# A change to a kernel

A Trainium2 kernel in raw Bass. Each change is traced through the code before it is run; then its result is given, and at the end why.

## The inputs

From the reference program:

~~~python
D_MODEL = 1024
BATCH = 1
SEQ = 1024
DEPTH = 1
CTX_LEN = 256
GRID_W = 64
D_MIX = D_MODEL
D_LRU = D_MIX // 2
LRU_BLOCKS = 8
LRU_BLOCK_W = D_LRU // LRU_BLOCKS
CONV_W = 4
LRU_C = 8.0
GLA_HEADS = 4
D_GLA_V = D_MIX - D_LRU
D_GLA_K = D_GLA_V // 2
GLA_DK = D_GLA_K // GLA_HEADS
GLA_DV = D_GLA_V // GLA_HEADS
GATE_RANK = 16
GATE_TAU = 16.0
GLA_CHUNK = 64
N_EXPERTS = 32
TOP_K = 4
D_EXPERT = D_MODEL
SWIGLU_LIMIT = 7.0
SWIGLU_ALPHA = 1.702
MOE_BLOCK = 128
N_MOD = 6
DEEPNORM_ALPHA = (2.0 * DEPTH) ** 0.25
DEEPNORM_BETA = (8.0 * DEPTH) ** -0.25
LN_EPS = 1e-5
RMS_EPS = 1e-6
SPLIT_SIZES = (D_LRU, D_LRU, D_GLA_K, D_GLA_K, D_GLA_V, D_GLA_V, GATE_RANK)
D_IN = sum(SPLIT_SIZES)
SPLIT_POINTS = tuple(sum(SPLIT_SIZES[:i + 1]) for i in range(len(SPLIT_SIZES) - 1))
kernel_name = "hymba_rglru_gla_moe_dit_layer"
f32 = jnp.float32
~~~

The reference program's inputs, by name, type and shape:

~~~text
x: float32 [1, 1024, 1024]
c: float32 [1, 1024]
ctx: float32 [1, 256, 1024]
c_ctx: float32 [1024]
w_ada: float32 [1, 1024, 6144]
b_ada: float32 [1, 6144]
w_in: float32 [1, 1024, 2576]
conv_w: float32 [1, 4, 512]
conv_b: float32 [1, 512]
lru_wa: float32 [1, 2, 8, 64, 64]
lru_ba: float32 [1, 2, 512]
lru_wx: float32 [1, 2, 8, 64, 64]
lru_bx: float32 [1, 2, 512]
lru_lam: float32 [1, 2, 512]
gla_wa: float32 [1, 2, 16, 256]
gla_ba: float32 [1, 2, 256]
gla_norm_g: float32 [1, 512]
w_out: float32 [1, 1024, 1024]
ln1_g: float32 [1, 1024]
ln1_b: float32 [1, 1024]
w_router: float32 [1, 1024, 32]
b_router: float32 [1, 32]
w_gate: float32 [1, 32, 1024, 1024]
b_gate: float32 [1, 32, 1024]
w_up: float32 [1, 32, 1024, 1024]
b_up: float32 [1, 32, 1024]
w_down: float32 [1, 32, 1024, 1024]
b_down: float32 [1, 32, 1024]
ln2_g: float32 [1, 1024]
ln2_b: float32 [1, 1024]
~~~

## The kernel

This version passes the check below. Parts that the changes do not touch are left out, as marked.

~~~python
import math
from contextlib import ExitStack
import concourse.bass as bass
from concourse import mybir
ALU = mybir.AluOpType
ACT = mybir.ActivationFunctionType
AX_X = mybir.AxisListType.X
F32 = mybir.dt.float32
I32 = mybir.dt.int32
U32 = mybir.dt.uint32
P = 128
BANK = 512
ds = bass.ds
class Chain:
    def __init__(self, eng, sem):
        self.eng, self.sem, self.n = eng, sem, 0
    def link(self, ins):
        self.n += 1
        ins.then_inc(self.sem, 1)
        self.eng.wait_ge(self.sem, self.n)
def layer(nc, x, c, ctx, c_ctx, w_ada, b_ada, w_in, conv_w, conv_b, lru_wa, lru_ba, lru_wx, lru_bx,
          lru_lam, gla_wa, gla_ba, gla_norm_g, w_out, ln1_g, ln1_b, w_router, b_router, w_gate,
          b_gate, w_up, b_up, w_down, b_down, ln2_g, ln2_b, out):
    SEQ, D = x.shape[1], x.shape[2]
    CTX = ctx.shape[1]
    L = SEQ + CTX
    GRID_W = 64
    ROWS = SEQ // GRID_W
    KD = D // P
    NT, NTC = SEQ // P, CTX // P
    D_LRU = conv_w.shape[2]
    JL = D_LRU // P
    DK, DV = 64, 128
    HEADS = (D - D_LRU) // DV
    PAIRS = HEADS // 2
    RANK = gla_wa.shape[2]
    CH = 64
    NCH, NCHC = SEQ // CH, CTX // CH
    NE, TOPK = w_router.shape[2], 4
    ALPHA = 2.0 ** 0.25
    LN_EPS, RMS_EPS = 1e-5, 1e-6
    LIMIT, SWIGLU = 7.0, 1.702
    HT, QR = 64, 32
    QW = D // 4
    MAXJ = NE - 1 + SEQ * TOPK // P
    OUTER, INNER = 16, 4
    assert OUTER * INNER >= MAXJ + 1
    JOBS = OUTER * INNER
    JW = JOBS + 4
    GUP, DNP = 8, 4
    NC = 8
    J_TYP, J_ORD, J_E, J_FIRST, J_LIVE, J_NJ, J_STORED, J_THREE = range(8)
    TROWS = OUTER * INNER + 4
    NOTOKEN = 1 << 20
    segs_all = [(0, 512), (512, 1024), (1024, L)]
    segs_lat = segs_all[:2]
    h2_dram = nc.dram_tensor("h2_rows", [SEQ, D], F32).ap()
    acc_dram = nc.dram_tensor("stream_rows", [SEQ, D], F32).ap()
    tab_dram = nc.dram_tensor("job_table", [P, NC], I32).ap()
    ctxs = ExitStack()
    with ctxs:
        def sb(name, shape, dt=F32):
            return ctxs.enter_context(nc.sbuf_tensor(name, shape, dt))
        def sem(name):
            return ctxs.enter_context(nc.semaphore(name))
# ... lines 66 to 77 left out
        C_C, C_CTX, C_BADA, C_CONVW, C_CONVB = 0, 8, 16, 32, 48
        C_BA, C_BX, C_LAM, C_GBA, C_GN, NPAR = 52, 60, 68, 76, 80, 84
        AW = 45056
        arena = sb("arena", [P, AW])
        def reg(off, *shape):
            n = 1
            for s in shape:
                n *= s
            assert off + n <= AW
            v = arena[:, off:off + n]
            if len(shape) == 2:
                v = v.rearrange("p (a b) -> p a b", a=shape[0])
            if len(shape) == 3:
                v = v.rearrange("p (a b c) -> p a b c", a=shape[0], b=shape[1])
            if len(shape) == 4:
                v = v.rearrange("p (a b c d) -> p a b c d", a=shape[0], b=shape[1], c=shape[2])
            return v
        O_YT, O_XL, O_QT, O_KT, O_V, O_AL, O_U, O_L, O_W, O_Z = (
            0, 8192, 13312, 15360, 17920, 23040, 24320, 34560, 39680, 42752)
        YT = reg(O_YT, KD, SEQ)
        XL = reg(O_XL, JL, L)
        QT = reg(O_QT, PAIRS, SEQ)
        KT = reg(O_KT, PAIRS, L)
        V = reg(O_V, NT + NTC, HEADS * DV)
        AL = reg(O_AL, L)
        wada1 = [reg(off, 2, 4 * BANK) for off in (0, 4096, O_U, O_U + 4096)]
        AS = 2 * P
# ... lines 105 to 111 left out
        WRING = 3
# ... lines 113 to 122 left out
        NSLOT = 2 + NCH
# ... lines 124 to 128 left out
        O_X1 = 24576
# ... lines 130 to 138 left out
        O_RT = o
        o = O_X1 + 18432
        OH = reg(o, NT, TOPK, NE); o += 1024
# ... lines 142 to 184 left out
        CW = D // 4
        tok_g = reg(O_X1 + 18432, 4, JW).bitcast(I32)
        gidx = lw[:, 1808:1812].bitcast(U32)
        slots = masks[:, 0, :].bitcast(F32)
# ... lines 189 to 194 left out
        csil = sb("csil", [P, KD, 2])
        wa_sb = sb("wa_sb", [P, 2, 2 * P])
        decay = sb("decay", [P, 2, 2, NCH + NCHC])
        ssq, rr = par[:, C_BADA:C_BADA + 2 * NT], par[:, C_C:C_C + 2 * NT]
        ring = [reg(2048 * q, 2, D) for q in range(GUP + DNP)]
        o = O_X1 + 8192
        xg = reg(o, D); o += 1024
        xT = reg(o, KD, P); o += 1024
        gb = reg(o, D); o += 1024
        ub = reg(o, D); o += 1024
        sg = reg(o, D); o += 1024
        aT = reg(o, KD, P); o += 1024
        act_rows = reg(O_X1 + 19456, D)
        yb = reg(o, D); o += 1024
        ebias = reg(o, 3, D); o += 3072
        assert o <= AW
        xacc = reg(16384, 2, D)
        brow = adarow[0:1, 0:3, :].rearrange("p a b -> p (a b)")
        mod2 = ada1[:, :, :, :].rearrange("p a b c -> p (a b c)")[:, 0:2 * KD].rearrange("p (s k) -> p s k", s=2)
        fin = reg(0, NT, D)
        ln2r = reg(8192, 2, D)
        lnx = reg(10240, 2, D)
        EARLY = 4
        last_is = reg(O_X1 + 4096, EARLY, P)
        last_tok = lw[:, 620:621]
        psall = ctxs.enter_context(nc.psum_tensor("psall", [P, 8 * BANK], F32))
# ... lines 221 to 223 left out
        FULL = [(0, P, 0, 0, D)]
        HALF = [(HT * j, HT * j + HT, 0, BANK * j, BANK) for j in range(2)]
        QUARTER = [(QR * j, QR * j + QR, BANK, QW * j, QW) for j in range(4)]
        JOB_KINDS = {4: (FULL, 0, D), 3: (HALF + QUARTER, 0, BANK + QW), 2: (HALF, 0, BANK), 1: (QUARTER, BANK, BANK + QW)}
        QUARTER_AT = {1: 0, 3: HT}
# ... lines 229 to 261 left out
        x_scaled, x_stored = sem("x_scaled"), [sem("x_stored0"), sem("x_stored1")]
        iota_ready, top_exp_in, top_exp, tab_stored, tab_ready = (
            sem("iota_ready"), sem("top_exp_in"), sem("top_exp"), sem("tab_stored"), sem("tab_ready"))
        tab_col, moe_clear, mod_turned = sem("tab_col"), sem("moe_clear"), sem("mod_turned")
        y_biased, w_now = sem("y_biased"), sem("w_now")
        d_gu = [sem(f"d_gu{q}") for q in range(GUP)]
        d_dn = [sem(f"d_dn{q}") for q in range(DNP)]
        d_bias, d_bdn, bias_spread, bdn_spread = sem("d_bias"), sem("d_bdn"), sem("bias_spread"), sem("bdn_spread")
        gu_used, dn_used, gu_free = sem("gu_used"), sem("dn_used"), sem("gu_free")
        xg_ready, xT_ready = sem("xg_ready"), sem("xT_ready")
        g_biased, sg_ready, u_clipped, ug_ready, act_ready = (
            sem("g_biased"), sem("sg_ready"), sem("u_clipped"), sem("ug_ready"), sem("act_ready"))
        act_spread, aT_ready = sem("act_spread"), sem("aT_ready")
        y_dve, y_stored, yq_stored, yb_free = sem("y_dve"), sem("y_stored"), sem("yq_stored"), sem("yb_free")
        gidx_ready, sidx_ready = sem("gidx_ready"), sem("sidx_ready")
        d_fin = [sem(f"d_fin{t}") for t in range(NT)]
        d_ln2, ln2_scaled, fin_ready, fin_stored = (
            sem("d_ln2"), sem("ln2_scaled"), sem("fin_ready"), sem("fin_stored"))
        row_mid, row_sq = sem("row_mid"), sem("row_sq")
        JB = 5
        CQ, CK, CV = 2 * D_LRU, 2 * D_LRU + PAIRS * P, 2 * D_LRU + 2 * PAIRS * P
        CG = CV + HEADS * DV
        CA = CG + HEADS * DV
        jobs = []
        tiles = [("conv", j, j * P, P) for j in range(JL)]
# ... lines 287 to 291 left out
        for n, (kind, j, c0, w) in enumerate(tiles):
# ... lines 293 to 301 left out
        NPA, NPV = counts
# ... lines 303 to 317 left out
        last_tile = {n: i for i, (_, _, _, n) in enumerate(jobs) if n is not None}
        def arena_rev(ap, n):
            return ap[:, n - 1::-1]
        def uT_in(n):
            v = ps[4 + n % 4]
            return v[:, :].rearrange("p (r w) -> p r w", w=GRID_W) if n < 16 else v[:, 0:CTX]
        def uT_out(n):
            return colmajor(uT[:, n % 8, 0:SEQ], 8 * (n // 8), 8) if n < 16 else uT[:, n % 8, SEQ:L]
        def grid_half(ap, seg):
            w0, w1 = seg[0] // ROWS, seg[1] // ROWS
            return ap.rearrange("p (r w) -> p w r", w=GRID_W)[:, w0:w1, :]
        def grid_cols(ap, w0, w1):
            return ap.rearrange("p (r w) -> p w r", w=GRID_W)[:, w0:w1, :]
        def half(ap):
            return ap[:, :].rearrange("p (w r) -> p w r", r=ROWS)
        def colmajor(ap, r0, nr):
            return ap.rearrange("p (w r) -> p r w", r=ROWS)[:, r0:r0 + nr, :]
        order = [[NCH + i for i in range(NCHC)] + list(range(NCH)),
                 [NCH + NCHC - 1 - i for i in range(NCHC)] + list(range(NCH))[::-1]]
        def slot(n):
            return n % 2 if n < NCHC else 2 + n - NCHC
        NS = NCHC + NCH
        def settle(eng):
            eng.sem_inc(settled, 1)
        KEY_GROUPS = [(0, [(0, t) for t in range(4)]), (1, [(0, t) for t in range(4, 8)]),
                      (2, [(0, 8), (0, 9), (1, 8), (1, 9)]), (3, [(1, t) for t in range(4)]),
                      (0, [(1, t) for t in range(4, 8)])]
        STATE_GROUPS = [list(range(8)), list(range(8, 16)), list(range(16, NS - 1))]
        def state_at(pr, g, d, n):
            before_ = 2 * sum(len(m) for m in STATE_GROUPS[:g]) + d * len(STATE_GROUPS[g])
            return 2 * pr * (NS - 1) + before_ + STATE_GROUPS[g].index(n) + 1
        def chunked(ap):
            return ap.rearrange("p (a b i) -> p b a i", a=4, b=KD)
        def natural(ap):
            return ap.rearrange("p (b a i) -> p b a i", a=4, b=KD)
        def by_feature(ap):
            return ap.rearrange("p (i b) -> p b i", b=KD)
        def by_block(ap):
            return ap.rearrange("p (b i) -> p b i", b=KD)
        def o_at(T, h):
            return ps[4 + 2 * h + T // 4][:, (T % 4) * P:(T % 4 + 1) * P]
        def total(T):
            return psall[:, 2 * T * BANK:(2 * T + 2) * BANK] if T < EARLY else fin[:, T]
        block = ctxs.enter_context(nc.Block())
        @block.sync
        def _(sp):
            def rows(src, n):
                return src.rearrange("(a b) -> a b", b=P) if n else src
            at = [0]
            def param(ap, n):
                sp.dma_start(prow[at[0]:at[0] + n, :], ap).then_inc(d_par, 16)
                at[0] += n
            param(c[0].rearrange("(a b) -> a b", b=P), 8)
# ... lines 371 to 386 left out
            def proj_tile(n):
                _, _, c0, w = tiles[n]
                if n >= WRING:
                    sp.wait_ge(proj_done, last_tile[n - WRING] + 1)
                sp.dma_start(wring[n % WRING][:, :, 0:w], win_v[:, :, c0:c0 + w]).then_inc(d_win[n % WRING], 16)
            def ada_piece(i):
                if i:
                    sp.wait_ge(ada_summed, i)
                c0 = 2 * D + i * AS
                sp.dma_start(wada2, wada_v[:, :, c0:c0 + AS]).then_inc(d_adaw, 16)
# ... lines 397 to 429 left out
            def gu_pieces(e, u):
                for q in range(GUP):
                    if u is not None:
                        sp.wait_ge(gu_used, GUP * u + (q + 1))
                    w_v = (w_gate, w_up)[q % 2][0].rearrange("e (q c p) n -> e q p c n", c=2, p=P)[:, q // 2]
                    sp.dma_start(ring[q], w_v[ds(e, 1)].rearrange("a p c n -> p (a c) n")).then_inc(d_gu[q], 16)
# ... lines 436 to 455 left out
            def dn_pieces(e, u):
                for q in range(DNP):
                    sp.wait_ge(dn_used, DNP * u + (q + 1))
                    w_v = w_down[0].rearrange("e (p k) n -> e p k n", k=KD)[:, :, 2 * q:2 * q + 2]
                    sp.dma_start(ring[GUP + q], w_v[ds(e, 1)].rearrange("a p c n -> p (a c) n")).then_inc(d_dn[q], 16)
            def bias_rows(e):
                for g, b_v in enumerate((b_gate, b_up)):
                    sp.dma_start(brow[:, g * D:(g + 1) * D], b_v[0][ds(e, 1)]).then_inc(d_bias, 16)
            def down_row(e):
                sp.dma_start(brow[:, 2 * D:3 * D], b_down[0][ds(e, 1)]).then_inc(d_bdn, 16)
# ... lines 466 to 469 left out
            with sp.Fori(0, OUTER) as o4:
                live = sp.value_load(tab[0:1, ds(o4 * (INNER * NC) + J_LIVE, 1)], min_val=0, max_val=1)
                with sp.If(live > 0):
                    with sp.Fori(0, INNER) as i4:
                        u = o4 * INNER + i4
                        nxt = sp.value_load(tab[0:1, ds(u * NC + (2 * NC + J_FIRST), 1)], min_val=0, max_val=1)
                        with sp.If(nxt > 0):
                            e = sp.value_load(tab[0:1, ds(u * NC + (2 * NC + J_E), 1)], min_val=0, max_val=NE - 1)
                            spread = sp.value_load(tab[0:1, ds(u * NC + (NC + J_ORD), 1)], min_val=16, max_val=16 * NE)
                            sp.wait_ge(bias_spread, spread)
                            settle(sp)
                            bias_rows(e)
                            gu_pieces(e, u)
                        now = sp.value_load(tab[0:1, ds(u * NC + (NC + J_FIRST), 1)], min_val=0, max_val=1)
                        with sp.If(now > 0):
                            ed = sp.value_load(tab[0:1, ds(u * NC + (NC + J_E), 1)], min_val=0, max_val=NE - 1)
                            with sp.If(u > 0):
                                spread = sp.value_load(tab[0:1, ds(u * NC + J_ORD, 1)], min_val=16, max_val=16 * NE)
                                sp.wait_ge(bdn_spread, spread)
                                settle(sp)
                            down_row(ed)
# ... lines 491 to 540 left out
        def down(pe, kind, u, order_):
            pe.wait_ge(aT_ready, u + 1)
            pe.wait_ge(y_biased, u + 1)
            sweeps = {4: ("full",), 3: ("half", "quarter"), 2: ("half",), 1: ("quarter",)}[kind]
            for sweep in sweeps:
                for k in range(KD):
# ... lines 547 to 564 left out
                    if k % 2 and sweep == sweeps[-1]:
                        mm.then_inc(dn_used, 1)
        def by_kind(eng, t, what):
            with eng.If(t > 2):
                with eng.If(t > 3):
                    what(4)
                with eng.Else():
                    what(3)
                eng.nop()
            with eng.Else():
                with eng.If(t == 2):
                    what(2)
                with eng.If(t == 1):
                    what(1)
                eng.nop()
        def job_row(eng, regs, row):
            eng.reg_load(regs, tab[0:1, ds(row * NC, len(regs))])
        def typ_of(eng, reg):
            return eng.snap(reg, min_val=0, max_val=4)
        def ord_of(eng, reg, bounded):
            eng.reg_alu(bounded, reg, 16, ALU.max)
            return eng.snap(bounded, min_val=16, max_val=16 * NE)
        @block.tensor
        def _(pe):
# ... lines 589 to 599 left out
            def turn_ada():
                pe.wait_ge(arow1_ready, 4)
                for q in range(2 * KD):
                    j, m = q // 4, q % 4
                    r = slice(32 * j, 32 * j + 2)
                    mm = pe.transpose(ps[j][:, 2 * m:2 * m + 2], arow1[r, m * P:(m + 1) * P], ident[r, r])
                mm.then_inc(arow1_out, 1)
# ... lines 607 to 633 left out
            for what, i in plan:
# ... lines 635 to 647 left out
                if what == "ada":
# ... lines 649 to 652 left out
                    pe.wait_ge(ada_summed, i)
                    pe.wait_ge(lru_sig, min(3 * i + 3, 12 * JL))
                    pe.matmul(ps[7][:, CTX:CTX + AS], ones[:, :], ada_sum, start=True, stop=True).then_inc(ada2_mm, 1)
                if what == "z":
# ... lines 657 to 683 left out
            def turn_keys(pr):
                pe.wait_ge(qk_decayed, 4 * pr + 4)
                for g, (bank, group) in enumerate(KEY_GROUPS):
                    if g == 4:
                        pe.wait_ge(ke_ready, 5 * pr + 1)
                    for c, (d, t) in enumerate(group):
                        mm = pe.transpose(ps[bank][:, c * P:(c + 1) * P], gLA[:, d, t * P:(t + 1) * P], ident[:, :])
                    mm.then_inc(ke_turned, 1)
# ... lines 692 to 704 left out
            def scores(pr, T):
                if T >= 2:
                    pe.wait_ge(sc_ready, 2 * (NT * pr + T - 1))
                for d in range(2):
                    for h in range(2):
                        mm = pe.matmul(ps[2 * (T % 2) + h][:, d * P:(d + 1) * P],
                                       gK[pr][64 * h:64 * h + 64, d, T * P:(T + 1) * P],
                                       gQ[pr][64 * h:64 * h + 64, d, T * P:(T + 1) * P], start=True, stop=True)
                mm.then_inc(sc_mm, 1)
# ... lines 714 to 729 left out
            def mix(pr):
                pe.wait_ge(s_ready, 2 * (pr + 1) * (NS - 1))
                scores(pr, 0)
                for T in range(NT):
                    if T + 1 < NT:
                        scores(pr, T + 1)
                    outputs(pr, T)
            def turn_outputs(pr):
                for T in range(NT):
                    pe.wait_ge(on_act, NT * pr + 4 * (T // 4) + 4)
                    if pr:
                        pe.wait_ge(on_dve, 4 * (T // 4) + 4)
                    for h in range(2):
                        mm = pe.transpose(o_at(T, h), gN[:, T, h, :], ident[:, :])
                    mm.then_inc(on_turned, 1)
# ... lines 745 to 762 left out
            def ranks(T):
                pe.wait_ge(sel_ready, T + 1)
                if T:
                    pe.matmul(ps[7][:, T * NE:(T + 1) * NE], ones[:, :], Mc[:, T - 1, :], start=True, stop=False,
                              skip_group_check=True)
                pe.matmul(ps[7][:, T * NE:(T + 1) * NE], tri[:, :], Mx[:, T, :], start=(T == 0), stop=True,
                          skip_group_check=True).then_inc(rank_mm, 1)
            def out_lru(t):
                if t >= 2:
                    pe.wait_ge(y_gated, 2 * (t - 1))
                for s in range(2):
                    for k in range(JL):
                        pe.matmul(ps[2 * (t % 2) + s][:, :], YT[:, k, t * P:(t + 1) * P],
                                  wout[:, k, s * BANK:(s + 1) * BANK], start=(k == 0), stop=False)
            def out_gla(t):
                for s in range(2):
                    for k in range(JL, KD):
                        mm = pe.matmul(ps[2 * (t % 2) + s][:, :], YT[:, k, t * P:(t + 1) * P],
                                       wout[:, k, s * BANK:(s + 1) * BANK], start=False, stop=(k == KD - 1))
                    mm.then_inc(out_mm, 1)
            def turn_rows(T):
                pe.wait_ge(x1_ready, T + 1)
                if T >= 1:
                    pe.wait_ge(h2T_ready, 2 * T)
                for k in range(KD):
                    mm = pe.transpose(ps[4 + k // 4][:, (k % 4) * P:(k % 4 + 1) * P],
                                      X1[:, T, k * P:(k + 1) * P], ident[:, :])
                    if k % 4 == 3:
                        mm.then_inc(h2_turned, 1)
            def first_rows(T):
                pe.wait_ge(list_in, T + 1)
                pe.matmul(ps[0][:, 0:TOPK], first_is[:, T, :], id1[:, T, :], start=(T == 0), stop=(T == NT - 1),
                          skip_group_check=True).then_inc(list_mm, 1)
            def logits(T):
                if T == 0:
                    pe.wait_ge(d_rt, 32)
                pe.wait_ge(h2T_ready, 2 * T + 2)
                if T >= 1:
                    pe.wait_ge(sel_ready, T)
                for k in range(KD):
                    mm = pe.matmul(ps[6][:, 0:NE], h2T[:, k, :], wrt[:, k, :],
                                   start=(k == 0), stop=(k == KD - 1))
                mm.then_inc(logit_mm, 1)
                if T >= 1:
                    ranks(T - 1)
# ... lines 808 to 860 left out
            pe.wait_ge(tab_ready, 16)
            typ_p, ord_p, typ_c, ord_c, typ_n, ord_n, wait_p, wait_c = (
                pe.alloc_register(f"pe_{n}") for n in ("typ_p", "ord_p", "typ_c", "ord_c", "typ_n", "ord_n", "wait_p", "wait_c"))
            job_row(pe, [typ_p, ord_p], 1)
            job_row(pe, [typ_c, ord_c], 2)
            t0, o0 = typ_of(pe, typ_p), ord_of(pe, ord_p, wait_p)
            by_kind(pe, t0, lambda kind: gate_up(pe, kind, 0, o0, 0, KD // 2))
            job_lists()
            by_kind(pe, t0, lambda kind: gate_up(pe, kind, 0, o0, KD // 2, KD))
            with pe.Fori(0, OUTER) as o4:
                with pe.If(typ_of(pe, typ_p) + typ_of(pe, typ_c) > 0):
                    with pe.Fori(0, INNER) as i4:
                        u = o4 * INNER + i4 + 1
                        with pe.If(typ_of(pe, typ_p) + typ_of(pe, typ_c) > 0):
                            t, on_ = typ_of(pe, typ_c), ord_of(pe, ord_c, wait_c)
                            by_kind(pe, t, lambda kind: gate_up(pe, kind, u, on_, 0, KD))
                            tp, op_ = typ_of(pe, typ_p), ord_of(pe, ord_p, wait_p)
                            job_row(pe, [typ_n, ord_n], u + 2)
                            by_kind(pe, tp, lambda kind: down(pe, kind, u, op_))
# ... lines 880 to 883 left out
            def sum_rows(T, w, rows, first):
                for h in range(2):
                    mm = pe.matmul(ps[2 * T + h], w, rows[:, h * BANK:(h + 1) * BANK], start=first, stop=not first)
                return mm
# ... lines 888 to 897 left out
        def _(act):
# ... lines 899 to 904 left out
            for j in (0, 2):
                act.copy(arow1[32 * j:32 * j + 2, :], ps[1][32 * j:32 * j + 2, :]).then_inc(arow1_ready, 1)
            act.wait_ge(ada1_ready, 1)
            for n in range(0, 24, 2):
# ... lines 909 to 913 left out
            def logit_size(pr, d):
                n = 3 * (2 * pr + d)
                if pr:
                    act.wait_ge(qk_decayed, 4 * pr)
                gbias = par[:, C_GBA + d * PAIRS + pr:C_GBA + d * PAIRS + pr + 1]
                for b, (s0, s1) in enumerate(segs_all):
                    act.wait_ge(z_min, n + b + 1)
                    act.activation(gBC[d][:, s0:s1], ps[JB + b][:, 0:s1 - s0], ACT.Abs, bias=gbias).then_inc(z_abs, 1)
            def log_term(pr, d):
                n = 2 * pr + d
                act.wait_ge(z_abs, 3 * n + 3)
                act.activation(gBC[d], gBC[d], ACT.Exp, scale=-1.0).then_inc(z_log, 1)
                act.wait_ge(z_log, 2 * n + 1)
                act.activation(gBC[d], gBC[d], ACT.Ln, bias=1.0).then_inc(z_log, 1)
            def decays(pr, d):
                n = 2 * pr + d
                act.wait_ge(cum_step, 8 if pr else 2 * n + 2)
                act.activation(gQ[pr][:, d], gBC[d][:, 0:SEQ], ACT.Exp, scale=1.0 / 16).then_inc(eq_act, 1)
                act.activation(gK[pr][:, d], gBC[d][:, 0:SEQ], ACT.Exp, scale=-1.0 / 16).then_inc(eq_act, 1)
                act.wait_ge(ends_in, 2 * n + 2)
                act.activation(gLA[:, d], gLA[:, d], ACT.Exp, scale=1.0 / 16).then_inc(ends_exp, 1)
                act.activation(decay[:, pr, d], decay[:, pr, d], ACT.Exp, scale=1.0 / 16).then_inc(ends_exp, 1)
            act.wait_ge(cl_ready, 2)
            for what, i in plan:
# ... lines 938 to 971 left out
                else:
# ... lines 973 to 982 left out
                    elif by_act[i]:
                        act.wait_ge(proj_done, i + 1)
                        if kind == "v":
                            act.copy(V[:, j, :], src[:, :]).then_inc(proj_act, 1)
                        elif kind == "gate":
                            ng = 2 * j + seg[0] // BANK
# ... lines 989 to 994 left out
            def keys_out(pr):
                for g, (bank, group) in enumerate(KEY_GROUPS):
                    act.wait_ge(ke_turned, 5 * pr + g + 1)
                    if pr and g == 0:
                        act.wait_ge(s_ready, 2 * (NS - 1))
                    for d in sorted({d for d, _ in group}):
                        c = [i for i, (e, _) in enumerate(group) if e == d]
                        t = [group[i][1] for i in c]
                        mm = act.copy(gKT[:, d, t[0]:t[-1] + 1, :],
                                      ps[bank][:, c[0] * P:(c[-1] + 1) * P].rearrange("p (a b) -> p a b", b=P))
                    mm.then_inc(ke_ready, 1)
            def squares(pr, T):
                act.wait_ge(o_mm, NT * pr + 4 * (T // 4) + 4)
                if pr and T == 0:
                    act.wait_ge(rms_root, 1)
                    act.wait_ge(on_turned, NT)
                for h in range(2):
                    mm = act.activation(gN[:, T, h, :], o_at(T, h),
                                        ACT.Square, accum_out=ssq[:, 2 * T + h:2 * T + h + 1])
                mm.then_inc(ssq_ready, 1)
            def root(pr):
                act.wait_ge(ssq_ready, NT * (pr + 1))
                if pr:
                    act.wait_ge(rr_ready, pr)
                act.activation(ssq[:, :], ssq[:, :], ACT.Sqrt, scale=1.0 / DV, bias=eps_rms[:, :]).then_inc(rms_root, 1)
            def scaled(pr, T, h):
                return act.activation(gN[:, T, h, :], o_at(T, h),
                                      ACT.Copy, scale=rr[:, 2 * T + h:2 * T + h + 1])
# ... lines 1023 to 1044 left out
            def std(n):
                act.wait_ge(var_ready, n + 1)
                act.activation(small[:, 48:49], small[:, 13:14], ACT.Sqrt, bias=eps_ln[:, :]).then_inc(std_ready, 1)
            act.wait_ge(mod_turned, 1)
            act.copy(mod2, ps[6][:, 2 * NE:2 * NE + 4 * KD].rearrange("p (s k a) -> p s k a", s=2, a=2)[:, :, :, 0]).then_inc(ada1_ready, 1)
            std(0)
            for T in range(NT):
# ... lines 1052 to 1057 left out
                for b in range(2 if T + 1 < NT else 1):
                    act.wait_ge(h2_turned, 2 * T + b + 1)
                    if b == 0 and T:
                        act.wait_ge(logit_mm, T)
                    for k in range(4 * b, 4 * b + 4):
                        mm = act.activation(h2T[:, k, :], ps[4 + b][:, (k % 4) * P:(k % 4 + 1) * P], ACT.Identity,
                                            bias=mod2[:, 0, k:k + 1], scale=mod2[:, 1, k:k + 1])
                    mm.then_inc(h2T_ready, 1)
                if T + 1 < NT:
                    std(T + 1)
            act.wait_ge(top_exp_in, 1)
            act.activation(ev, ev, ACT.Exp).then_inc(top_exp, 1)
            def spread(u, kind):
                act.wait_ge(act_ready, u + 1)
                if kind == 1:
                    act.nop().then_inc(act_spread, 1)
                    return
                if kind == 4:
                    moves = [(t, a, QW * a) for t in range(4) for a in range(4)]
                else:
                    moves = [(t, 2 * j + h, QW * h) for t in range(2) for j in range(2) for h in range(2)]
                for t, a, c in moves:
                    of = QR * t + (0 if kind == 4 else HT * (a // 2))
                    mm = act.copy(by_block(act_rows[QR * a:QR * a + QR, QW * t:QW * t + QW]),
                                  by_feature(ub[of:of + QR, c:c + QW]))
                mm.then_inc(act_spread, 1)
            act.wait_ge(tab_ready, 16)
            typ_p, typ_c = (act.alloc_register(f"act_{n}") for n in ("typ_p", "typ_c"))
            act.reg_mov(typ_p, 0)
            job_row(act, [typ_c], 1)
            with act.Fori(0, OUTER) as o4:
                with act.If(typ_of(act, typ_p) + typ_of(act, typ_c) > 0):
                    with act.Fori(0, INNER) as i4:
                        u = o4 * INNER + i4
                        with act.If(typ_of(act, typ_p) > 0):
                            by_kind(act, typ_of(act, typ_p), lambda kind: spread(u, kind))
                            act.nop()
                        with act.If(typ_of(act, typ_c) > 0):
                            act.wait_ge(g_biased, u + 1)
                            act.activation(sg, gb, ACT.Sigmoid, scale=SWIGLU).then_inc(sg_ready, 1)
                        act.reg_mov(typ_p, typ_c)
                        job_row(act, [typ_c], u + 2)
                    act.nop()
            def row_total(T):
                if T < EARLY:
                    act.wait_ge(half_mm, 3 + T)
                else:
                    act.wait_ge(d_fin[T], 16)
                act.activation(lnx[:, 0], total(T), ACT.Copy, accum_out=ln_sum[:, T:T + 1]).then_inc(row_mid, 1)
            def row_mean(T):
                act.wait_ge(row_mid, 2 * T - 1)
                act.activation(ln_neg[:, T:T + 1], ln_sum[:, T:T + 1], ACT.Copy, scale=-1.0 / D).then_inc(row_mid, 1)
            def row_squares(T):
                act.wait_ge(row_mid, 2 * T)
                act.activation(lnx[:, 1], total(T), ACT.Square, bias=ln_neg[:, T:T + 1],
                               accum_out=ln_sq[:, T:T + 1]).then_inc(row_sq, 1)
            def row_std(T):
                act.wait_ge(row_sq, T)
                act.activation(ln_std[:, T:T + 1], ln_sq[:, T:T + 1], ACT.Sqrt, scale=1.0 / D, bias=eps_ln[:, :]).then_inc(std_ready, 1)
# ... lines 1117 to 1128 left out
        def _(dve):
# ... lines 1130 to 1169 left out
            def logit_min(pr, d):
                n = 3 * (2 * pr + d)
                gbias = par[:, C_GBA + d * PAIRS + pr:C_GBA + d * PAIRS + pr + 1]
                for b, (s0, s1) in enumerate(segs_all):
                    dve.wait_ge(z_mm, n + b + 1)
                    dve.tensor_scalar(gZ[pr][:, d, s0:s1], ps[JB + b][:, 0:s1 - s0], gbias, 0.0, ALU.add, ALU.min).then_inc(z_min, 1)
            def cumulate(pr, d):
                n = 2 * pr + d
# ... lines 1178 to 1195 left out
            def decayed(pr, d):
                n = 2 * pr + d
                dve.wait_ge(eq_act, 2 * n + 1)
                dve.tensor_tensor(gQ[pr][:, d], gQ[pr][:, d], QT[:, pr], ALU.mult)
                dve.wait_ge(eq_act, 2 * n + 2)
                dve.tensor_tensor(gK[pr][:, d], gK[pr][:, d], KT[:, pr, 0:SEQ], ALU.mult).then_inc(qk_decayed, 1)
                dve.wait_ge(ends_exp, 2 * n + 1)
                dve.tensor_tensor(gLA[:, d], gLA[:, d], KT[:, pr], ALU.mult).then_inc(qk_decayed, 1)
# ... lines 1204 to 1319 left out
            def causal(pr, T):
                dve.wait_ge(sc_mm, NT * pr + T + 1)
                if T >= 2 or pr:
                    dve.wait_ge(o_mm, NT * pr + T - 1)
                if T < 2 and not pr:
                    dve.wait_ge(gla_const, 2)
                for h in range(2):
                    dve.copy_predicated(gSc[:, T % 2, h], masks[:, :, :],
                                        ps[2 * (T % 2) + h][:, 0:2 * P].rearrange("p (d b) -> p d b", d=2)).then_inc(sc_ready, 1)
            def invert(pr):
                dve.wait_ge(rms_root, pr + 1)
                if pr:
                    dve.wait_ge(on_act, NT)
                dve.reciprocal(rr[:, :], ssq[:, :]).then_inc(rr_ready, 1)
            def gate_outputs(pr):
                for T in range(NT):
                    dve.wait_ge(on_turned, NT * pr + 4 * (T // 4) + 4)
                    for h in range(2):
                        H = 2 * pr + h
                        yv = YT[:, JL + H].rearrange("p (r w) -> p w r", w=GRID_W)[:, 8 * T:8 * T + 8, :]
                        ov = o_at(T, h).rearrange("p (w r) -> p w r", r=ROWS)
                        dve.scalar_tensor_tensor(out=yv, in0=ov, scalar=par[:, C_GN + H:C_GN + H + 1], in1=yv, op0=ALU.mult,
                                                 op1=ALU.mult).then_inc(gla_done, 1)
# ... lines 1343 to 1371 left out
            def stats(v):
                for s in range(2):
                    link(dve.bn_stats(st[:, 6 * s:6 * s + 6], v[:, s * BANK:(s + 1) * BANK]))
                link(dve.bn_aggr(mv, st))
                dve.nop().then_inc(var_ready, 1)
                nstat[0] += 1
                dve.wait_ge(std_ready, nstat[0])
                link(dve.reciprocal(small[:, 49:50], small[:, 48:49]))
# ... lines 1380 to 1397 left out
            def first_ranks(T, done):
                dve.wait_ge(rank_mm, done)
                link(dve.tensor_copy(rank0[:, T:T + 1], ps[7][:, T * NE:T * NE + 1]))
            def first_slots(T):
                dve.tensor_scalar(first_is[:, T, :], slots, rank0[:, T:T + 1], Mx[:, T, 0:1], ALU.is_equal,
                                  ALU.mult).then_inc(list_in, 1)
# ... lines 1404 to 1444 left out
            def weigh(u, kind, order_):
                parts, lo, hi = JOB_KINDS[kind]
                dve.wait_ge(y_dve, u + 1)
                if kind > 1:
# ... lines 1449 to 1454 left out
                dve.wait_ge(yb_free, u + 1)
                for p0, p1, c, b, n in parts:
                    mm = dve.tensor_tensor(yb[p0:p1, c:c + n], psY[p0:p1, c:c + n], ebias[p0:p1, 2, b:b + n], ALU.add)
                mm.then_inc(y_biased, 1)
                dve.wait_ge(w_now, u + 1)
                dve.wait_ge(y_biased, u + 2)
                for p0, p1, c, b, n in parts:
                    mm = dve.scalar_tensor_tensor(out=yb[p0:p1, c:c + n], in0=yb[p0:p1, c:c + n],
                                                  scalar=(wcolq if c else wcol)[p0:p1],
                                                  in1=adarow[p0:p1, 3, b:b + n], op0=ALU.mult, op1=ALU.mult)
                mm.then_inc(y_dve, 1)
            def turn_rows_in():
                dve.transpose(xT.rearrange("p b (t s) -> p t b s", t=4), xg.rearrange("p (t b i) -> p t b i", t=4, b=KD)).then_inc(xT_ready, 1)
            def swiglu(u, kind):
                parts, lo, hi = JOB_KINDS[kind]
                s7 = 1.0 / (1.0 + math.exp(-SWIGLU * LIMIT))
                dve.wait_ge(gu_used, u * GUP + GUP)
                dve.wait_ge(bias_spread, order_)
                for p0, p1, c, b, n in parts:
                    mm = dve.tensor_tensor(gb[p0:p1, c:c + n], psG[p0:p1, c:c + n], ebias[p0:p1, 0, b:b + n], ALU.add)
                mm.then_inc(g_biased, 1)
                for p0, p1, c, b, n in parts:
                    mm = dve.scalar_tensor_tensor(out=ub[p0:p1, c:c + n], in0=psU[p0:p1, c:c + n], scalar=1.0,
                                                  in1=ebias[p0:p1, 1, b:b + n], op0=ALU.add, op1=ALU.add)
                mm.then_inc(gu_free, 1)
                w = slice(lo, hi)
                dve.wait_ge(gu_free, u + 2)
                dve.tensor_scalar(ub[:, w], ub[:, w], 1.0 - LIMIT, 1.0 + LIMIT, ALU.max, ALU.min).then_inc(u_clipped, 1)
                dve.wait_ge(g_biased, u + 1)
                dve.wait_ge(u_clipped, u + 1)
                dve.scalar_tensor_tensor(out=ub[:, w], in0=gb[:, w], scalar=LIMIT, in1=ub[:, w], op0=ALU.min,
                                         op1=ALU.mult).then_inc(ug_ready, 1)
                dve.wait_ge(sg_ready, u + 1)
                dve.wait_ge(ug_ready, u + 1)
                for p0, p1, c, b, n in parts:
                    if p0 == 0:
                        w = slice(c, c + n)
                        out, in0, in1 = ub[:, w], sg[:, w], ub[:, w]
                        if c:
                            out, in0, in1 = by_block(act_rows[:, w]), by_feature(in0), by_feature(in1)
                        mm = dve.scalar_tensor_tensor(out=out, in0=in0, scalar=s7, in1=in1, op0=ALU.min, op1=ALU.mult)
                mm.then_inc(act_ready, 1)
            def turn_act(kind):
                lo, hi = JOB_KINDS[kind][1] // QW, JOB_KINDS[kind][2] // QW
                dve.transpose(aT.rearrange("p b (t s) -> p t b s", t=4)[:, lo:hi],
                              act_rows.rearrange("p (t b i) -> p t b i", t=4, b=KD)[:, lo:hi]).then_inc(aT_ready, 1)
            first_ranks(NT - 1, NT + 1)
            first_slots(NT - 1)
            CNT, NQ, NJ, IJ, JS, NN, IO, ON, T0, T1, PAD, N3, I3 = range(13)
            r = lambda i: rt[:, i]
            ri = lambda i: rt[:, i].bitcast(I32)
            link(dve.tensor_copy(r(CNT), ps[7][:, NT * NE:(NT + 1) * NE]))
            link(dve.memset(r(ON), 1.0))
            def cumulative(dst, src):
                link(dve.tensor_tensor_scan(r(dst), r(ON), r(src), 0.0, ALU.mult, ALU.add))
            dve.wait_ge(list_mm, NT)
            dve.tensor_tensor(first4, ps[0][:, 0:TOPK], quarter_of, ALU.mult).then_inc(list_ready, 1)
            link(dve.tensor_scalar(r(CNT)[:, 0:1], r(CNT)[:, 0:1], 1.0, None, ALU.max))
            link(dve.tensor_scalar(ri(T0), r(CNT), float(QR - 1), None, ALU.add))
            link(dve.tensor_scalar(ri(T1), ri(T0), 5, None, ALU.logical_shift_right))
            link(dve.tensor_copy(r(NQ), ri(T1)))
# ... lines 1516 to 1523 left out
            link(dve.tensor_tensor(r(JS), r(IJ), r(NJ), ALU.subtract))
            link(dve.tensor_scalar(r(NN), r(NQ), 1.0, None, ALU.min))
            cumulative(IO, NN)
            link(dve.tensor_scalar(r(N3), r(PAD), 1.0, None, ALU.is_equal))
            cumulative(I3, N3)
            U = small[:, 16:32]
# ... lines 1530 to 1556 left out
            turn_rows_in()
            dve.nop().then_inc(aT_ready, 1)
            dve.nop().then_inc(act_ready, 1)
            dve.nop().then_inc(y_dve, 2)
            dve.nop().then_inc(y_biased, 2)
# ... lines 1562 to 1600 left out
            for a in range(4):
                q = slice(QR * a, QR * a + QR)
                mm = dve.tensor_scalar(tok_g[q, :, 1:1 + JOBS], chunk_ids[q], 4.0, float(a - 4), ALU.mult, ALU.add)
            link(mm)
# ... lines 1605 to 1614 left out
            for h in range(2):
                q = slice(HT * h, HT * h + HT)
                link(dve.tensor_scalar(ids[q, 1], ids[q, 1], 2.0, float(h), ALU.mult, ALU.add))
            for h in range(4):
                q = slice(QR * h, QR * h + QR)
                link(dve.tensor_scalar(ids[q, 2:4], ids[q, 2:4], 4.0, float(h), ALU.mult, ALU.add))
            link(dve.tensor_tensor(tok_f[:, :, 1:1 + JOBS], ids, gone, ALU.add))
            dve.nop().then_inc(moe_clear, 1)
            dve.wait_ge(tab_ready, 16)
            typ_p, ord_p, typ_c, ord_c, typ_n, ord_n, wait_p, wait_c = (
                dve.alloc_register(f"dve_{n}") for n in ("typ_p", "ord_p", "typ_c", "ord_c", "typ_n", "ord_n", "wait_p", "wait_c"))
            rows_in, rows_n, wait_n = (dve.alloc_register(f"dve_{n}") for n in ("rows_in", "rows_n", "wait_n"))
            dve.reg_mov(typ_p, 0)
            dve.reg_mov(ord_p, 16)
            dve.reg_mov(rows_in, 64)
            job_row(dve, [typ_c, ord_c], 1)
            with dve.Fori(0, OUTER) as o4:
                with dve.If(typ_of(dve, typ_p) + typ_of(dve, typ_c) > 0):
                    with dve.Fori(0, INNER) as i4:
                        u = o4 * INNER + i4
                        tp = typ_of(dve, typ_p)
                        with dve.If(tp > 0):
                            dve.wait_ge(act_spread, u)
                            settle(dve)
                            by_kind(dve, tp, turn_act)
                        job_row(dve, [typ_n, ord_n], u + 2)
                        with dve.If(typ_of(dve, typ_n) > 0):
                            dve.reg_alu(rows_n, typ_n, 16, ALU.mult)
                            dve.reg_alu(rows_in, rows_in, rows_n, ALU.add)
                            dve.reg_alu(wait_n, rows_in, 64, ALU.max)
                            rows_due = dve.snap(wait_n, min_val=64, max_val=64 * JOBS)
                            dve.wait_ge(xg_ready, rows_due)
                            settle(dve)
                            dve.wait_ge(gu_used, u * GUP + GUP)
                            settle(dve)
                            turn_rows_in()
                        order_ = ord_of(dve, ord_c, wait_c)
                        by_kind(dve, typ_of(dve, typ_c), lambda kind: swiglu(u, kind))
                        with dve.If(tp > 0):
                            orderp = ord_of(dve, ord_p, wait_p)
                            with dve.If(typ_of(dve, typ_c) < 1):
                                link(dve.tensor_copy(last_tok, tok_f[:, 0, ds(u, 1)]))
                                for T in range(EARLY):
                                    link(dve.tensor_scalar(last_is[:, T, :], slots, float(P * T), last_tok, ALU.add, ALU.is_equal))
                            by_kind(dve, tp, lambda kind: weigh(u, kind, orderp))
                            dve.nop()
                        for to, of in ((typ_p, typ_c), (ord_p, ord_c), (typ_c, typ_n), (ord_c, ord_n)):
                            dve.reg_mov(to, of)
                    dve.nop()
            dve.wait_ge(d_ln2, 32)
# ... lines 1665 to 1680 left out
        def _(pool):
# ... lines 1682 to 1723 left out
            def gather(col, n, kind):
                pool.tensor_copy(gidx.bitcast(I32).unsqueeze(2), tok_g[:, :, col]).then_inc(gidx_ready, 1)
                pool.wait_ge(gidx_ready, n)
                settle(pool)
                rows_in(kind)
            def rows_in(kind):
                for t in range(kind):
                    pool.indirect_dma_start(out=xg[:, CW * t:CW * (t + 1)], out_offset=None,
                                            in_=h2_dram.rearrange("a (j n) -> (a j) n", n=CW),
                                            in_offset=bass.IndirectOffsetOnAxis(ap=gidx[:, t:t + 1], axis=0)).then_inc(xg_ready, 16)
            def scatter(u, kind):
                if kind > 1:
# ... lines 1736 to 1741 left out
                def add_rows(index, cols, n):
                    to = acc_dram.rearrange("a (j n) -> (a j) n", j=n) if n > 1 else acc_dram
                    return pool.indirect_dma_start(out=to, out_offset=bass.IndirectOffsetOnAxis(ap=index, axis=0),
                                                   in_=yb[:, cols], in_offset=None, bounds_check=n * SEQ - 1,
                                                   oob_is_err=False, compute_op=ALU.add)
                if kind == 4:
                    add_rows(sidx, slice(0, D), 1).then_inc(y_stored, 16)
                if kind == 3:
                    done = pool.value_load(tab[0:1, ds(u * NC + J_THREE, 1)], min_val=16, max_val=16 * NE)
                    add_rows(sidxq, slice(BANK, BANK + QW), 4).then_inc(yq_stored, 16)
                    pool.wait_ge(yq_stored, done)
                    settle(pool)
                if kind in (2, 3):
                    add_rows(sidx, slice(0, BANK), 2).then_inc(y_stored, 16)
                if kind == 1:
                    add_rows(sidxq, slice(BANK, BANK + QW), 4).then_inc(y_stored, 16)
            pool.wait_ge(moe_clear, 1)
            rows_in(4)
# ... lines 1760 to 1769 left out
            def spread_rows():
                pool.partition_broadcast(ebias[:, 0:2].rearrange("p a n -> p (a n)"), brow[:, 0:2 * D]).then_inc(bias_spread, 16)
            def spread_down():
                pool.partition_broadcast(ebias[:, 2], brow[:, 2 * D:3 * D]).then_inc(bdn_spread, 16)
# ... lines 1774 to 1822 left out
_INS = ['x', 'c', 'ctx', 'c_ctx', 'w_ada', 'b_ada', 'w_in', 'conv_w', 'conv_b', 'lru_wa', 'lru_ba', 'lru_wx', 'lru_bx',
        'lru_lam', 'gla_wa', 'gla_ba', 'gla_norm_g', 'w_out', 'ln1_g', 'ln1_b', 'w_router', 'b_router', 'w_gate',
        'b_gate', 'w_up', 'b_up', 'w_down', 'b_down', 'ln2_g', 'ln2_b']
def kernel(**inputs):
# ... lines 1827 to 1832 left out
    for name in _INS:
        a = _np.ascontiguousarray(inputs[name])
        arrays[f"in_{name}_dram"] = a
        args.append(nc.dram_tensor(f"in_{name}_dram", a.shape, _mybir.dt.from_np(a.dtype), kind="ExternalInput").ap())
    args.append(nc.dram_tensor("out_dram", inputs["x"].shape, _mybir.dt.float32, kind="ExternalOutput").ap())
# ... lines 1838 to 1841 left out
~~~

## The check

Each version is built for the chip and then run in the instruction-level simulator with its race detector on. The run must end, and the outputs must be finite and agree with the reference within bounds. A version can fail by a data race, a semaphore race, a deadlock, NaN or inf, wrong values, a read of memory that it has not written, or a refusal by the build. The simulator fills memory that was never written with NaN and refuses most reads of bytes that still belong to an earlier tile. The race detector takes semaphore waits and drains, with what follows from them, as order. Queue order serves between TensorE's matmuls and transposes, except in the row-tile case below; on another engine it does not order a compute instruction's write after an earlier compute instruction's read, whatever the distance. It also counts as data races, when nothing orders them, two engines on one PSUM bank and 32-partition quadrant, reads included; two matmuls from different row tiles of one tiling mode into one bank and quadrant; and two Pool instructions in which different Q7 cores both read or both write the same 16 partitions, the cores being counted from each operand's start partition. A wait on an engine's compute instruction covers its earlier compute instructions. Most reads of SBUF or PSUM bytes last written under another tensor's name are refused, padding included.

## Change 1, to the kernel above

~~~diff
--- before.py
+++ after.py
@@ -204,7 +204,6 @@
         ub = reg(o, D); o += 1024
         sg = reg(o, D); o += 1024
         aT = reg(o, KD, P); o += 1024
-        act_rows = reg(O_X1 + 19456, D)
         yb = reg(o, D); o += 1024
         ebias = reg(o, 3, D); o += 3072
         assert o <= AW
@@ -271,7 +270,7 @@
         xg_ready, xT_ready = sem("xg_ready"), sem("xT_ready")
         g_biased, sg_ready, u_clipped, ug_ready, act_ready = (
             sem("g_biased"), sem("sg_ready"), sem("u_clipped"), sem("ug_ready"), sem("act_ready"))
-        act_spread, aT_ready = sem("act_spread"), sem("aT_ready")
+        aT_ready = sem("aT_ready")
         y_dve, y_stored, yq_stored, yb_free = sem("y_dve"), sem("y_stored"), sem("yq_stored"), sem("yb_free")
         gidx_ready, sidx_ready = sem("gidx_ready"), sem("sidx_ready")
         d_fin = [sem(f"d_fin{t}") for t in range(NT)]
@@ -352,8 +351,6 @@
             return ap.rearrange("p (b a i) -> p b a i", a=4, b=KD)
         def by_feature(ap):
             return ap.rearrange("p (i b) -> p b i", b=KD)
-        def by_block(ap):
-            return ap.rearrange("p (b i) -> p b i", b=KD)
         def o_at(T, h):
             return ps[4 + 2 * h + T // 4][:, (T % 4) * P:(T % 4 + 1) * P]
         def total(T):
@@ -1067,20 +1064,6 @@
                     std(T + 1)
             act.wait_ge(top_exp_in, 1)
             act.activation(ev, ev, ACT.Exp).then_inc(top_exp, 1)
-            def spread(u, kind):
-                act.wait_ge(act_ready, u + 1)
-                if kind == 1:
-                    act.nop().then_inc(act_spread, 1)
-                    return
-                if kind == 4:
-                    moves = [(t, a, QW * a) for t in range(4) for a in range(4)]
-                else:
-                    moves = [(t, 2 * j + h, QW * h) for t in range(2) for j in range(2) for h in range(2)]
-                for t, a, c in moves:
-                    of = QR * t + (0 if kind == 4 else HT * (a // 2))
-                    mm = act.copy(by_block(act_rows[QR * a:QR * a + QR, QW * t:QW * t + QW]),
-                                  by_feature(ub[of:of + QR, c:c + QW]))
-                mm.then_inc(act_spread, 1)
             act.wait_ge(tab_ready, 16)
             typ_p, typ_c = (act.alloc_register(f"act_{n}") for n in ("typ_p", "typ_c"))
             act.reg_mov(typ_p, 0)
@@ -1089,9 +1072,6 @@
                 with act.If(typ_of(act, typ_p) + typ_of(act, typ_c) > 0):
                     with act.Fori(0, INNER) as i4:
                         u = o4 * INNER + i4
-                        with act.If(typ_of(act, typ_p) > 0):
-                            by_kind(act, typ_of(act, typ_p), lambda kind: spread(u, kind))
-                            act.nop()
                         with act.If(typ_of(act, typ_c) > 0):
                             act.wait_ge(g_biased, u + 1)
                             act.activation(sg, gb, ACT.Sigmoid, scale=SWIGLU).then_inc(sg_ready, 1)
@@ -1486,18 +1466,24 @@
                                          op1=ALU.mult).then_inc(ug_ready, 1)
                 dve.wait_ge(sg_ready, u + 1)
                 dve.wait_ge(ug_ready, u + 1)
-                for p0, p1, c, b, n in parts:
-                    if p0 == 0:
-                        w = slice(c, c + n)
-                        out, in0, in1 = ub[:, w], sg[:, w], ub[:, w]
-                        if c:
-                            out, in0, in1 = by_block(act_rows[:, w]), by_feature(in0), by_feature(in1)
-                        mm = dve.scalar_tensor_tensor(out=out, in0=in0, scalar=s7, in1=in1, op0=ALU.min, op1=ALU.mult)
-                mm.then_inc(act_ready, 1)
+                dve.scalar_tensor_tensor(out=ub[:, w], in0=sg[:, w], scalar=s7, in1=ub[:, w], op0=ALU.min,
+                                         op1=ALU.mult).then_inc(act_ready, 1)
+            def turn_part(p0, p1, q0, t, c):
+                return dve.transpose(aT[q0:q0 + p1 - p0, :, QR * t:QR * t + QR],
+                                     by_feature(ub[p0:p1, c:c + QW]))
             def turn_act(kind):
-                lo, hi = JOB_KINDS[kind][1] // QW, JOB_KINDS[kind][2] // QW
-                dve.transpose(aT.rearrange("p b (t s) -> p t b s", t=4)[:, lo:hi],
-                              act_rows.rearrange("p (t b i) -> p t b i", t=4, b=KD)[:, lo:hi]).then_inc(aT_ready, 1)
+                if kind == 4:
+                    for t in range(4):
+                        for a in range(4):
+                            mm = turn_part(QR * t, QR * t + QR, QR * a, t, QW * a)
+                if kind in (2, 3):
+                    for t in range(2):
+                        for a in range(4):
+                            of = HT * (a // 2) + QR * t
+                            mm = turn_part(of, of + QR, QR * a, t, QW * (a % 2))
+                if kind in (1, 3):
+                    mm = turn_part(0, P, 0, 2, BANK)
+                mm.then_inc(aT_ready, 1)
             first_ranks(NT - 1, NT + 1)
             first_slots(NT - 1)
             CNT, NQ, NJ, IJ, JS, NN, IO, ON, T0, T1, PAD, N3, I3 = range(13)
@@ -1634,8 +1620,7 @@
                         u = o4 * INNER + i4
                         tp = typ_of(dve, typ_p)
                         with dve.If(tp > 0):
-                            dve.wait_ge(act_spread, u)
-                            settle(dve)
+                            dve.wait_ge(act_ready, u + 1)
                             by_kind(dve, tp, turn_act)
                         job_row(dve, [typ_n, ord_n], u + 2)
                         with dve.If(typ_of(dve, typ_n) > 0):
~~~

### Trace

1. The hunks, in order.
 - `act_rows = reg(O_X1 + 19456, D)` goes.
 - The semaphore `act_spread` goes; `aT_ready` stays.
 - The helper `by_block` goes.
 - ACT's `spread(u, kind)` goes. It waited on `act_ready`, copied `ub` into `act_rows` and incremented `act_spread`.
 - The call to `spread` goes from ACT's job loop.
 - In `swiglu`, the last product becomes one instruction over `ub[:, w]`. `turn_part` is new, and `turn_act` now transposes from `ub` straight into `aT`.
 - DVE's loop waits on `act_ready` at `u + 1` instead of `act_spread` at `u`, and drops one `settle(dve)`.

2. Names. The printed uses of `act_rows`, `by_block` and `act_spread` are all removed. `by_feature` stays. Lines left out could hold another use, and nothing printed shows one. No arena region grows, so no space sum is needed.

3. The `act_ready` count. The setup has `dve.nop().then_inc(act_ready, 1)`, giving 1; `swiglu(0)` brings 2 and `swiglu(1)` brings 3. At trip u=0 `typ_p` is 0, so there is no wait. At u=1 DVE waits for 2, which is job 0's product. At u=30 it waits for 31, which is job 29's. The increment always precedes the wait on the same queue, so no hang arises. The read of `ub` by the transposes therefore follows the completed write. The dropped `settle` increments a semaphore whose reader is not printed, so no conclusion rests on it.

4. The width of the product. `w = slice(lo, hi)` is set before the clip and is no longer rebound. Kind 4 gives 0:1024, kind 3 gives 0:768, kind 2 gives 0:512, kind 1 gives 512:768. These are the columns the parts covered before. `sg` is written by ACT over its full width, and `ub` is written over `parts` on all 128 partitions. The in-place product uses one index for input and output. Values agree.

5. Do the transposes place features correctly? `turn_part` for kind 4, t=1, a=2 reads `ub[32:64, 512:768]` as (32, 8, 32) with element (s, b, i) at column 512 + 8i + b. It writes `aT[64:96, :, 32:64]`, so `aT[64+i, b, 32+s]` holds feature 8(64+i)+b of token 32+s. `w_down` is viewed as `"e (p k) n -> e p k n"` with k=8, so feature 8p+k belongs at partition p, block k. That matches.
 - Kind 2, t=1, a=3: `of` = 64+32 = 96 and column 256, which in HALF is feature 512+256 = 768 of token 32. The output starts at partition 96. Right.
 - Kinds 1 and 3, last call: `ub[0:128, 512:768]` into `aT[:, :, 64:96]`, the same t=2 slot the old `lo`=2 gave. Each quadrant transposes its own 32x32 blocks. Right.

6. Operand legality. Each transpose has one SBUF input and an SBUF output, both fp32, in 32x32 blocks. Input and output start partitions are multiples of 32. The Trainium skill's hang condition for the Vector engine needs two SBUF tensor inputs in different quadrants; these have one. The single product reads `sg` and `ub`, both from partition 0.

7. ACT lost a wait: can its sigmoid overwrite `sg` while `swiglu(u-1)` still reads it? ACT waits for `g_biased` at u+1, incremented by the add in `swiglu(u)`. That add lies later in DVE's queue than the read of `sg`, and a wait on an engine's compute instruction covers its earlier compute instructions. Closed.

8. `aT` is written while PE might still read the previous job. PE's `down` for that job precedes its bias-added result in `weigh`, run in the previous trip; its wait lines there are left out. The write of `aT` stands at the same place in the loop as before, so the change alters nothing in that order.

9. The reader of `ub` has moved from ACT to DVE. What orders the next write of `ub` after it? Trip u=1:
 - DVE waits `act_ready` >= 2, then `turn_act` issues up to 16 transposes reading `ub`; the last increments `aT_ready`.
 - If a next job exists: waits on `xg_ready` and `gu_used` >= 16, then `turn_rows_in()`.
 - `swiglu(1)`: waits on `gu_used` >= 16 and `bias_spread`, then the add into `gb`, then `dve.scalar_tensor_tensor(out=ub[p0:p1, c:c + n], in0=psU...)`, with no wait between the last two.
 Before, ACT's copies read `ub`, and DVE's wait on `act_spread` ordered this write after them. Now the order must come from a wait that covers the transposes.

10. Testing those waits. `gu_used` 16 comes from PE's `gate_up` for job 1. PE runs `gate_up` of job u first and only then `down`, whose `pe.wait_ge(aT_ready, u + 1)` is the printed wait on the transposes. So reaching 16 does not imply that the transposes ended. The `xT` that `gate_up(1)` needs was turned at trip 0, before them. `gate_up` is partly left out, but its place ahead of `down` gives it no evident need for `aT_ready`. `xg_ready` answers to gathers for job 2; the `xT_ready` that covers trip 1's transposes comes from a later instruction, `turn_rows_in` at trip 1. `bias_spread` concerns the expert's bias rows, and for a job that is not first of its expert it was met long before.

11. Is DVE's queue order enough? The check states that, off TensorE, queue order does not order a write after an earlier read, whatever the distance. The Trainium skill's Vector page likewise warns that the drain between DVE instructions is no fence for data. The first own-engine wait that would cover the transposes is `dve.wait_ge(gu_free, u + 2)`, which comes after the `ub` write itself. By contrast, the old DVE rewrite of `act_rows` sat behind `ug_ready`, which did cover the earlier transpose. The same bytes meet: for kind 4, `ub[:, 0:1024]` is both read and rewritten. The question stays open.

12. Weighing. Layout, counts and legality hold. The unordered pair is DVE's transposes reading `ub` and the same trip's `swiglu` writing `ub`, present at every trip with both a previous and a current job, from u=1. Only an unseen wait in `gate_up` could close it. The forecast is a data race on `ub`.

Verdict before the run: it fails with a data race (chance of passing: 10 in 100).

### Result

The version failed with a data race.

~~~text
RaceCondition: Single-core race (core 0)
WRITE(arena) without proper synchronization with prior op READ(arena) which is DVE instruction #760, but this WRITE is only synchronized with DVE instructions through #759.
Prior Instruction I-5614 : DVE StreamTranspose out=[dt.float32@arena_set+37888:[[45056, 32], [128, 8], [1, 32]]] in=[dt.float32@arena_set+35840:[[45056, 32], [1, 8], [8, 32]]] 
Current Instruction I-5713 : DVE TensorScalarPtr out=[dt.float32@arena_set+35840:[[45056, 128], [1, 1024]]] in=[dt.float32@psall_set+1024:[[4096, 128], [1, 1024]], 1, dt.float32@arena_set+40960:[[45056, 128], [1, 1024]]] op0=AluOpType.add reverse0=False op1=AluOpType.add reverse1=False apply_transpose=False is_tensor_scalar_addr=False is_scalar_tensor_tensor=True is_tensor_tensor_scan=False negate_second_output=False  update:S[gu_free]++1
~~~

## Trying a fix

Steps 9 to 12 found it. I-5614, DVE instruction #760, is the kind 4 transpose t=0, a=0, from `ub` at 35840 into `aT` at 37888. I-5713 is `swiglu`'s `gu_free` add writing `ub[:, 0:1024]`, ordered only through #759. A wait on `aT_ready` must come before that write.

~~~diff
--- before.py
+++ after.py
@@ -1454,4 +1454,5 @@
                     mm = dve.tensor_tensor(gb[p0:p1, c:c + n], psG[p0:p1, c:c + n], ebias[p0:p1, 0, b:b + n], ALU.add)
                 mm.then_inc(g_biased, 1)
+                dve.wait_ge(aT_ready, u + 1)
                 for p0, p1, c, b, n in parts:
                     mm = dve.scalar_tensor_tensor(out=ub[p0:p1, c:c + n], in0=psU[p0:p1, c:c + n], scalar=1.0,
~~~

The setup nop leaves `aT_ready` at 1, which meets the wait at u=0. At trip u the last transpose of job u-1 brings u+1 before `swiglu(u)`, and covers the earlier ones, so the wait cannot hang. Later increments follow it on DVE. No space is added. `sg` and `gb` keep their waits. What remains is a second fault hidden so far, such as an unseen use of the removed ordering or the dropped `settle`. Chance of passing: 85 in 100.

The patched version passed the check.

The run confirms that the added wait orders the rewrite under the checker, and that no second fault appears with `settle(dve)` still dropped; the patched version was not run on a chip. The patch cures the fault and keeps the whole change. It gives up only the freedom of the `ub` write to start before the turn ends; the add into `gb` stays ahead of the wait. The try names I-5614 a kind 4 transpose, but its printed operands do not fix the kind: in kinds 2 and 3 the call with t=0, a=0 has the same arguments. Only the write, 1024 columns on 128 partitions, is surely kind 4.

## Why change 1 failed

The deciding rule is the check's own: queue order on DVE does not order a write after an earlier read. In the passing kernel ACT's copies read `ub`, and DVE's wait on `act_spread` ordered the rewrite after them.

For the named pair only the checker objects, by the held model on the Trainium skill's Vector page (a model, not run): the next transpose starts its output in partition 32, another quadrant, so it waits until the first has finished. The stale values measured on that page are reads after writes. A kind 1 turn, which is one transpose from partition 0, and the last transpose of a kind 3 turn have no such transpose behind them, so this argument does not reach them.

The trace in hindsight. Step 12 claims too much in "present at every trip with both a previous and a current job": kind 1 uses `ub` columns 512:768 and kind 2 uses 0:512, so where one of these follows the other the turn and the rewrite share no bytes. The verdict does not rest on that. Step 5 ties the t=2 slot to "the old `lo`=2" for kinds 1 and 3, but only kind 1 had `lo`=2; kind 3 had `lo`=0 and `hi`=3, a range that takes in slot 2, so the placement stands. Steps 9 to 11 decided it: they walk trip u=1 and find the first covering own-engine wait, `gu_free`, only after the write of `ub`.

Step 10 leaned on unseen lines of `gate_up`; the first result settles that nothing there closes the pair. Step 8 leaned on hidden lines of `weigh`; the patched version's pass supports it under the checker. Step 3 rested nothing on the dropped `settle`, and the patched version passes without it. Recounted: `act_ready` stands at 31 after job 29, a kind 4 turn has 16 transposes, and kind 2's t=1, a=3 starts at partition 96 and feature 768.

To carry over. When a change moves the reads of a buffer from another engine to the engine that rewrites it, look for the order that replaces the removed cross-engine wait: before the rewrite there must be a wait or a drain that covers the last read, such as a wait on an increment by that read or by a later compute instruction of the same engine.
